# A change to a kernel

A Trainium2 kernel in Tile. Each change is traced through the code before it is run; then its result is given, and at the end why.

## The inputs

From the reference program:

~~~python
D_MODEL = 2048
BATCH = 1
SEQ = 256
DEPTH = 2
ATTN_WIDTH = D_MODEL // 2
DIFF_HEAD_DIM = 64
DIFF_HEADS = ATTN_WIDTH // (2 * DIFF_HEAD_DIM)
S5_WIDTH = D_MODEL // 2
S5_GROUP = 16
S5_GROUPS = S5_WIDTH // S5_GROUP
S5_STATE = 64
IN_WIDTH = 3 * ATTN_WIDTH + S5_WIDTH
MIX_WIDTH = ATTN_WIDTH + S5_WIDTH
Q_BLOCK = 128
RWKV_HEAD = 64
RWKV_HEADS = D_MODEL // RWKV_HEAD
DECAY_LORA = 96
AAA_LORA = 96
GATE_LORA = 256
D_FF = -(-8 * D_MODEL // (3 * 256)) * 256
N_EVEN = (DEPTH + 1) // 2
N_ODD = DEPTH // 2
RMS_EPS = 1e-6
GN_EPS = 64e-5
F32 = jnp.float32
kernel_name = "hybrid_diffattn_s5_rwkv7_sandwich"
~~~

The reference program's inputs, by name, type and shape:

~~~text
x: float32 [1, 256, 2048]
norm_gains: float32 [2, 4, 2048]
ev_w_in: float32 [1, 2048, 4096]
ev_lambda_qk: float32 [1, 4, 64]
ev_attn_subln: float32 [1, 128]
ev_s5_lambda_re: float32 [1, 64, 64]
ev_s5_lambda_im: float32 [1, 64, 64]
ev_s5_log_dt: float32 [1, 64]
ev_s5_b_re: float32 [1, 64, 64, 16]
ev_s5_b_im: float32 [1, 64, 64, 16]
ev_s5_c_re: float32 [1, 64, 16, 64]
ev_s5_c_im: float32 [1, 64, 16, 64]
ev_s5_d: float32 [1, 64, 16]
ev_s5_w_glu: float32 [1, 1024, 1024]
ev_w_out: float32 [1, 2048, 2048]
od_mu: float32 [1, 6, 2048]
od_w_r: float32 [1, 2048, 2048]
od_w_k: float32 [1, 2048, 2048]
od_w_v: float32 [1, 2048, 2048]
od_w0: float32 [1, 2048]
od_w1: float32 [1, 2048, 96]
od_w2: float32 [1, 96, 2048]
od_a0: float32 [1, 2048]
od_a1: float32 [1, 2048, 96]
od_a2: float32 [1, 96, 2048]
od_g1: float32 [1, 2048, 256]
od_g2: float32 [1, 256, 2048]
od_k_k: float32 [1, 2048]
od_k_a: float32 [1, 2048]
od_r_k: float32 [1, 32, 64]
od_ln_w: float32 [1, 2048]
od_ln_b: float32 [1, 2048]
od_w_o: float32 [1, 2048, 2048]
ffn_w_gate: float32 [2, 2048, 5632]
ffn_w_up: float32 [2, 2048, 5632]
ffn_w_down: float32 [2, 5632, 2048]
~~~

## The kernel

This version passes the check below. Parts that the changes do not touch are left out, as marked.

~~~python
import math
from contextlib import ExitStack, contextmanager
import numpy as np
import concourse.bass as bass
import concourse.tile as tile
from concourse import mybir
F32 = mybir.dt.float32
F32R = mybir.dt.float32r
BF16 = mybir.dt.bfloat16
I32 = mybir.dt.int32
AF = mybir.ActivationFunctionType
ALU = mybir.AluOpType
PSUM = bass.MemoryType.PSUM
DRAM = bass.MemoryType.DRAM
P = 128
T = 256
DM = 2048
KD = DM // P
DFF = 5632
KF = DFF // P
CB = 8
NBLK = 6208
GP = 4
NG = 16 // GP
C = 64
NC_ = T // C
LC = 32
# ... lines 28 to 43 left out
XP = 20000
SET = 0
OH = 5
# ... lines 47 to 53 stand in the diff
BE = "g"
NB = 1
GE = 'kr'
PG = 'r'
GW = True
SP = (1, 2, 3)
# ... lines 60 to 66 stand in the diff
def _const_global(i):
    ident = np.eye(P, dtype=np.float32)
    ones = np.ones((P, P), np.float32)
# ... lines 70 to 114 left out
def _layout(fn, i):
    parts = fn(i)
    arr = np.ascontiguousarray(np.concatenate([np.asarray(a, np.float32) for _, a in parts], 1))
    at, off = {}, 0
    for n, a in parts:
        at[n] = (off, a.shape[1])
# ... lines 121 to 168 left out
class Prog:
    def __init__(self, ctx, tc, d, layouts, dbg=None, stop=99):
# ... lines 171 to 173 left out
        self.strict, self.xw = False, []
        self.ahead = {}
        self.alias = {}
        E = ctx.enter_context
        self.cp = E(tc.tile_pool(name="cp", bufs=1))
        self.wp = E(tc.tile_pool(name="wp", bufs=3))
        self.sp = E(tc.tile_pool(name="sp", bufs=2))
# ... lines 181 to 184 left out
        self.order = []
        self.wcur = None
        with self.tc.high_priority(offset=50000):
# ... lines 188 to 205 left out
    def phase(self, name):
        with self.tc.tile_pool(name=name, bufs=2, reuse_waits="tile") as p:
# ... lines 208 to 210 left out
    def slot(self, tag, bufs, dt=F32, shape=None, pool=None):
        return (pool or self.pp).tile(shape or [P, 8, T], dt, tag=tag, name=self.nm(tag), bufs=bufs)
    def arr(self, tag, bufs, n, dt=F32, pool=None):
        ts = [self.slot(tag, bufs, dt, pool=pool) for _ in range(n // 8)]
        return [ts[k // 8][:, k % 8] for k in range(n)]
# ... lines 216 to 218 left out
    def xslots(self, dt=F32, shape=None):
        return self.slot("X", 2, dt, shape, self.sp)
# ... lines 221 to 226 left out
    def tmp(self, tag, shape=None, dt=F32):
        shape = shape or [P, T]
        n = math.prod(shape[1:])
        tag = self.alias.get(tag, tag)
        bufs, kb = self.TMP[tag]
        assert n <= kb * 256, (tag, shape)
        return (self.sp if tag in ("n", "ts") else self.pp).tile(shape, dt, tag=tag, name=self.nm(tag), bufs=bufs)
    def pg(self):
        return self.psg.tile([P, 512], F32, tag="pg", name=self.nm("pg"))
    def pa(self):
        return self.psa.tile([P, 512], F32, tag="pa", name=self.nm("pa"))
    def pb(self):
        return self.psb.tile([P, 512], F32, tag="pb", name=self.nm("pb"))
    def mm(self, out, lhsT, rhs, start=True, stop=True):
        self.pe(self.nc.tensor.matmul(out, lhsT, rhs, start=start, stop=stop))
    def warm(self, n):
        if n:
            w, ps = self.ident.bitcast(BF16), self.pa()
            for _ in range(n):
                self.pe(self.nc.tensor.matmul(ps[:, :T], w[:, :P], w, start=True, stop=True))
# ... lines 247 to 279 stand in the diff
        if zl is None:
            self.mm(o, self.block(w, k, m, True)[0], zh, start, stop)
            return
        h, l = self.block(w, k, m)
# ... lines 284 to 286 left out
    def n_outer(self, w, m, zH, zL=None, ks=None, ps=None, mid=None):
        self.lab(w + str(m // 4))
        ps = self.pg() if ps is None else ps
        ks = list(ks if ks is not None else range(len(zH)))
        for a, k in enumerate(ks):
            self.mmb(ps, w, k, m, zH[k], zL and zL[k], a == 0, a == len(ks) - 1)
            if mid and a == len(ks) * 3 // 4:
                mid()
        return ps[:, :T]
    def tile(self, w, m, zH, zL, ks=None):
        self.lab(w + str(m // 4))
        ps = self.pg()
        ks = list(ks if ks is not None else range(len(zH)))
        for a, k in enumerate(ks):
            self.lab(w + str(m // 4))
            self.mmb(ps, w, k, m, zH[k], zL[k], a == 0, a == len(ks) - 1)
            yield 1
        return ps[:, :T]
    def k_steps(self, wm, zH, zL=None, tags="gggaabbb"):
        pss = [getattr(self, "p" + tags[a])() for a in range(len(wm))]
        K = len(zH)
        self.lab(wm[0][0] + "k")
        for k in range(K):
            for (w, m), ps in zip(wm, pss):
                self.mmb(ps, w, k, m, zH[k], zL and zL[k], k == 0, k == K - 1)
            yield [p[:, :T] for p in pss]
    def k_outer(self, wm, zH, zL=None):
        for pss in self.k_steps(wm, zH, zL):
            pass
        return pss
    def hi(self):
        return self.tc.high_priority(offset=HP)
    def split(self, h, l, src, scale=None, lag=False):
        nc = self.nc
        if scale is None:
            nc.scalar.copy(h, src)
        else:
            nc.scalar.activation(h, src, AF.Copy, scale=scale)
        def rest():
            if scale is None:
                nc.vector.tensor_tensor(l, src, h.bitcast(F32), op=ALU.subtract)
            else:
                nc.vector.scalar_tensor_tensor(l, src, scale, h.bitcast(F32), op0=ALU.mult, op1=ALU.subtract)
        if lag:
            return rest
        rest()
    def rms_bc(self, acc, eps=1e-6, half=False, col=None, warm=(0, 0, 0)):
        nc = self.nc
        ps = self.pb()
        old, self.strict = self.strict, self.strict or warm[0] > 0
# ... lines 337 to 347 left out
        self.strict = old
        out = [pr]
        for f in sorted({1.0, half}, reverse=True) if half else []:
            R = self.tmp("n")
# ... lines 352 to 354 left out
    def spread(self, r2, warm=0):
# ... lines 356 to 362 left out
    def rms(self, ss, eps=1e-6):
        v = self.nc.vector
        s, ms, r = (self.tmp("ts", [P, 1]) for _ in range(3))
        v.tensor_reduce(s, ss, axis=mybir.AxisListType.X, op=ALU.add)
# ... lines 367 to 369 left out
    def rms_two(self, ss, msx, eps=1e-6):
        v, gp = self.nc.vector, self.nc.gpsimd
        s = self.tmp("ts", [P, 3])
        ms, r0, a, b, r1 = (self.tmp("ts", [P, 1]) for _ in range(5))
        v.tensor_reduce(s, ss, axis=mybir.AxisListType.X, op=ALU.add)
# ... lines 375 to 385 left out
    class Acc:
        def __init__(self, p):
            self.p, self.cur = p, []
        def add(self, src, last=False):
            p, nc = self.p, self.p.nc
            sq = p.tmp("n")
            nc.scalar.activation(sq, src, AF.Square)
            if self.cur and not last:
                nc.gpsimd.tensor_tensor(self.cur[0], self.cur[0], sq, op=ALU.add)
            else:
                self.cur.append(sq)
    def halves(self, slots):
        return [t.rearrange("p a b -> p (a b)") for t in slots]
    def load_x(self, src):
        x = self.halves([self.xslots() for _ in range(2)])
# ... lines 401 to 408 stand in the diff
    def wmm(self, ps, zh, zl, W, t, start, stop):
        ts, (h, l) = slice(t * P, t * P + P), W
# ... lines 411 to 465 stand in the diff
                for t in range(2):
                    if msx is None:
                        out.append(self.p.rms(self.ss[t][:, 0])[0])
                    else:
                        out.append(self.p.rms_two(self.ss[t], msx[t]))
            return out if msx is None else [list(a) for a in zip(*out)]
    def flip(self, ps, src):
        for i in range(src.shape[1] // P):
            self.pe(self.nc.tensor.transpose(ps[:, i * P:(i + 1) * P], src[:, i * P:(i + 1) * P], self.ident))
    def half(self, tiles, k, n, t):
        return tiles[k // 8][:, k % 8:k % 8 + n, t * P:(t + 1) * P]
    def dram(self, shape):
        n = self.nm("dr")
        return self.dp.tile(shape, F32, tag=n, name=n)
# ... lines 480 to 484 left out
    def exp_acc(self, x, n):
# ... lines 486 to 490 left out
        t2 = self.sm(n)
        v.tensor_scalar(t2, t, 12582912.0, None, op0=ALU.add)
        v.tensor_scalar(nf, t2, 12582912.0, None, op0=ALU.subtract)
# ... lines 494 to 516 left out
    def sincos(self, x, n):
# ... lines 518 to 520 left out
        t2 = self.sm(n)
        v.tensor_scalar(t2, t, 12582912.0, None, op0=ALU.add)
        v.tensor_scalar(nf, t2, 12582912.0, None, op0=ALU.subtract)
# ... lines 524 to 535 left out
        ps, pc = self.sm(n), self.sm(n)
# ... lines 537 to 542 left out
        v.scalar_tensor_tensor(s, ps, 1.0, q, op0=ALU.add, op1=ALU.mult)
# ... lines 544 to 550 left out
        for _ in range(2):
# ... lines 552 to 573 left out
    def lab(self, l):
        if hasattr(self.nc, "label"):
            self.nc.label = l
    def mid(self):
        return self.tc.high_priority(offset=MID)
    def even(self):
        nc, v, gp = self.nc, self.nc.vector, self.nc.gpsimd
        with self.phase("ev"):
# ... lines 582 to 605 left out
            mH, mL = self.arr("A", 2, 8, F32R), self.arr("A", 2, 8, F32R)
# ... lines 607 to 612 left out
            def s5():
                S = [S0, self.s5_tables(cf, 1)]
# ... lines 615 to 631 left out
            def main():
# ... lines 633 to 647 left out
                gH, gL = self.arr("Z", 4, 8, F32R), self.arr("Z", 4, 8, F32R)
                part = self.halves([self.slot("Z", 4) for _ in range(2)])
                yield from until(lambda: st["att"] >= OH)
                def first(n, nb=4):
                    pss = [self.pg(), self.pg()]
# ... lines 653 to 659 left out
                yield from first(12, 2)
                for m in range(8):
                    ps = yield from self.tile("glu", m, yH, yL)
                    with self.hi():
                        t, yg, o = self.tmp("t"), self.tmp("t"), self.tmp("t")
                        gp.tensor_tensor(yg, yH[m].bitcast(F32), yL[m].bitcast(F32), op=ALU.add)
                        nc.scalar.activation(t, ps, AF.Tanh, scale=0.5)
                        v.scalar_tensor_tensor(o, t, 1.0, yg, op0=ALU.add, op1=ALU.mult)
                        self.split(gH[m], gL[m], o, 0.5)
# ... lines 669 to 679 stand in the diff
            n = 0
            for d in main():
                n += d
# ... lines 683 to 689 stand in the diff
    def s5_setup(self, ce):
        nc, v = self.nc, self.nc.vector
        n = 32
        ldt, lre, lim = ce["ldt"], ce["lre"], ce["lim"]
        keep = self.slot("k", 1, shape=[P, 7, n])
        lr, phi, mag, sn, cs, fr, fi = (keep[:, i] for i in range(7))
# ... lines 696 to 704 left out
        nre, nim, den, t1, t2 = (self.sm(n) for _ in range(5))
        v.tensor_tensor(nre, mag, cs, op=ALU.mult)
        v.tensor_scalar(nre, nre, 1.0, None, op0=ALU.subtract)
        v.tensor_tensor(nim, mag, sn, op=ALU.mult)
        v.tensor_tensor(t1, lr, lr, op=ALU.mult)
        v.tensor_tensor(t2, lim, lim, op=ALU.mult)
        v.tensor_tensor(den, t1, t2, op=ALU.add)
# ... lines 712 to 720 left out
    def s5_tables(self, cf, qt):
        self.lab(f"s5t{qt}")
        nc, v, gp = self.nc, self.nc.vector, self.nc.gpsimd
        mag, sn, cs, fr, fi = cf
        NP = 8
        hs = slice(qt * NP, qt * NP + NP)
        S = self.slot("S", 2)
        flat = S.rearrange("p a b -> p (a b)")
        E = flat[:, 0:512].rearrange("p (j i s) -> p j i s", j=NP, i=2)
        M = flat[:, 512:1024].rearrange("p (j i s) -> p j i s", j=NP, i=2)
# ... lines 731 to 735 left out
        bc = lambda a, m: a[:, hs].unsqueeze(2).to_broadcast([P, NP, m])
# ... lines 737 to 760 left out
        gp.tensor_tensor(g, gE, bc(mag, 2), op=ALU.mult)
        w = [self.tmp("s", [P, NP, LC]) for i in range(4)]
        gp.tensor_tensor(w[0], Ec, bc(fr, LC), op=ALU.mult)
        gp.tensor_tensor(w[1], Es, bc(fi, LC), op=ALU.mult)
        gp.tensor_tensor(w[2], Ec, bc(fi, LC), op=ALU.mult)
        gp.tensor_tensor(w[3], Es, bc(fr, LC), op=ALU.mult)
# ... lines 767 to 775 left out
    def s5_in(self, S, qt, u):
        self.lab(f"s5i{qt}")
        nc, v, gp = self.nc, self.nc.vector, self.nc.gpsimd
        NP, M = 8, S["M"]
# ... lines 780 to 851 left out
    def attn_setup(self, ce):
# ... lines 853 to 859 left out
        keep = self.slot("lam", 1, shape=[P, 3])
# ... lines 861 to 866 left out
    def attn(self, ce, lam, h, q, k, vt, oH, oL, st):
# ... lines 868 to 874 left out
        pss = [self.pa(), self.pa()]
# ... lines 876 to 880 left out
        for qt in range(2):
            nk = P * (qt + 1)
            sc = self.tmp("t2", [P, 2, T])
            mx, nm, ss, rs, r1 = (self.tmp("ts", [P, 2]) for _ in range(5))
# ... lines 885 to 905 left out
        po = self.pb()
# ... lines 907 to 910 left out
        on = self.tmp("t")
# ... lines 912 to 916 left out
        for s in range(2):
            nc.scalar.activation(on[:, s * P:s * P + P], po[:, s * P:s * P + P], AF.Copy, scale=r2[:, s:s + 1])
        yield LA3
        self.lab(f"att{h}")
        pt2 = self.pb()
        for s in range(2):
            self.pe(nc.tensor.transpose(pt2[:, s * P:s * P + P], on[:, s * P:s * P + P], self.ident))
        self.split(oH, oL, pt2[:, :T], sub8)
    def ffn(self, x, l, macc):
        nc, v, gp = self.nc, self.nc.vector, self.nc.gpsimd
# ... lines 927 to 934 stand in the diff
                self.lab("stage")
                cs = slice(k * P, (k + n) * P)
                xp, xg = x[t][:, cs], m[t][:, cs]
                with self.hi():
                    v.scalar_tensor_tensor(xp, xg, R0[t], xp, op0=ALU.mult, op1=ALU.add)
                    eng.tensor_tensor(xg, xp, g, op=ALU.mult)
                    ps = self.pa()
                    self.flip(ps, xg)
                    pv = ps[:, :n * P].rearrange("p (a b) -> p a b", b=P)
                    self.split(self.half(sH, k, n, t), self.half(sL, k, n, t), pv)
                if k % 4 + n == 4:
# ... lines 946 to 970 stand in the diff
                    r, ms = self.rms(sx[t])
                    h = self.tmp("ts", [P, 1])
                    v.tensor_scalar(h, r, 0.5, None, op0=ALU.mult)
                    R.append(r), Rh.append(h), msx.append(ms)
            xs = [self.dram([P, DM]) for _ in range(2)]
            for t in range(2):
# ... lines 977 to 983 stand in the diff
                    with self.hi():
                        a, b = self.tmp("e", [P, 512]), self.tmp("e", [P, 512])
                        nc.scalar.activation(a, g[t], AF.Tanh, scale=Rh[t])
                        v.scalar_tensor_tensor(a, a, 1.0, g[t], op0=ALU.add, op1=ALU.mult)
                        nc.scalar.activation(b, u[t], AF.Copy, scale=Rh[t])
                        v.scalar_tensor_tensor(a, a, R[t], b, op0=ALU.mult, op1=ALU.mult)
                    todo.append((s, t, a))
            def flips():
                while todo:
                    s, t, a = todo.pop(0)
                    self.lab("flips")
                    with self.hi():
                        ps = self.pa()
# ... lines 997 to 1021 stand in the diff
    def mix_consts(self):
        v = self.nc.vector
        w = self.tmp("n")[:, :2 * 6 * KD].rearrange("p (a i k) -> p a i k", a=2, k=KD)
        mu, mu1 = w[:, 0], w[:, 1]
        self.nc.sync.dma_start(mu, self.d["cm"].rearrange("p (i k) -> p i k", k=KD))
        v.tensor_scalar(mu1, mu, -1.0, 1.0, op0=ALU.mult, op1=ALU.add)
        o = (4 * 1 + 0) * KD
        v.tensor_tensor(w.rearrange("p a i k -> p (a i) k"), w.rearrange("p a i k -> p (a i) k"),
                        self.gains[:, o:o + KD].unsqueeze(1).to_broadcast([P, 12, KD]), op=ALU.mult)
        self.mu = [a.rearrange("p i k -> p (i k)") for a in (mu, mu1)]
    def rwkv(self, x, macc):
# ... lines 1033 to 1044 stand in the diff
        return x, macc
    def rwkv_consts(self, co):
        v = self.nc.vector
# ... lines 1048 to 1071 left out
    def rwkv_keys(self, co, po, xs, x, m, R0, R1):
        nc, v, gp = self.nc, self.nc.vector, self.nc.gpsimd
        hs = [self.slot("H", 4) for _ in range(2)]
        h = [hs[k // 8][:, k % 8] for k in range(KD)]
        mu, mu1 = self.mu
        def mix1(j, k, t, pool=False):
            i = slice(j * KD + k, j * KD + k + 1)
            nc.scalar.activation(t[:, 1:], h[k][:, :T - 1], AF.Copy, scale=mu[:, i])
            gp.memset(t[:, 0:1], 0.0)
            if pool:
                u = self.tmp("m")
                nc.scalar.activation(u, h[k], AF.Copy, scale=mu1[:, i])
                gp.tensor_tensor(t, t, u, op=ALU.add)
            else:
                v.scalar_tensor_tensor(t, h[k], mu1[:, i], t, op0=ALU.mult, op1=ALU.add)
        def mix(j, HL, k):
# ... lines 1088 to 1124 stand in the diff
            for k in range(KD):
                mix1(j, k, H[k], k in MP[n])
            for i in range(2 if n == 2 else 1):
                ps = self.n_outer(w, i, H)
                t = self.tmp("m")
                if n == 2:
                    nc.scalar.activation(t, ps, AF.Tanh, scale=0.5)
                    v.tensor_scalar(t, t, 0.5, 0.5, op0=ALU.mult, op1=ALU.add)
                elif n == 0:
# ... lines 1134 to 1140 left out
        for j in range(NR, 16):
            if j == KM:
                kk = mixes(2)
            evac_r(j, self.n_outer("wr", j, *rr))
        Vs = self.xslots(shape=[P, 2, 2, 512])
        for j in range(16):
            if j % 2 == 0:
                gw = [(w, k, m) for m in (j, j + 1) for w, k in (("w2", 0), ("a2", 0), ("g2", 0), ("g2", 1))]
                gw = [self.block(*a, pool=GW) for a in gw]
                E = self.slot("H", 4, shape=[P, 2, NC_, 2, 2, C])
                E = [self.gates(co, hid, j + i, Rd[j + i], gw[4 * i:], E[:, i]) for i in range(2)]
# ... lines 1152 to 1158 stand in the diff
            if j == I1:
                with self.mid():
                    list(self.inverse2(co, po, 0, iv))
        if I1 > 15:
            with self.mid():
                list(self.inverse2(co, po, 0, iv))
        for _ in self.values(vv, 0, Vs[:, 0]):
            pass
        with self.mid():
            co["iv"] = self.inverse(co, po, 1)
        return vv, Vs
    def gates(self, co, hid, j, Rd, gw, E):
        nc, v, gp = self.nc, self.nc.vector, self.nc.gpsimd
        g, p = j // GP, j % GP
        col = lambda n: co[n][:, j:j + 1]
# ... lines 1174 to 1180 stand in the diff
        lora(ps[:, :T], gw[0], 0, True, True)
        lora(ps[:, T:], gw[1], 1, True, True)
        ld, ta, Pv, iv = (self.tmp("m") for _ in range(4))
        with self.hi():
            nc.scalar.activation(ld, ps[:, :T], AF.Tanh, scale=0.5, bias=col("w0h"))
            nc.scalar.activation(ta, ps[:, T:], AF.Tanh, scale=0.5, bias=col("a0h"))
# ... lines 1187 to 1190 left out
        nc.scalar.activation(iv, ld, AF.Exp, scale=-1.0)
# ... lines 1192 to 1195 left out
        nc.scalar.activation(kf, ta, AF.Identity, scale=col("hka"), bias=col("oka"))
# ... lines 1197 to 1202 left out
        ps = self.pb()
# ... lines 1204 to 1210 left out
    def pair(self, co, kk, j, E):
        nc, v = self.nc, self.nc.vector
        g, p, hf, j8 = j // GP, j % GP, j // 8, j % 8
        col = lambda n: co[n][:, j:j + 1]
        ch = lambda a: a.rearrange("p (c s) -> p c s", c=NC_)
        E, rk = E
        ps = self.n_outer("wk", j, *kk)
        self.lab(f"pair{j}")
        k = self.tmp("KR")
        with self.hi():
            nc.scalar.copy(k, ps)
        sq = self.tmp("m")
        nc.scalar.activation(sq, k, AF.Square, scale=col("k_k"))
        for i in range(2):
            o = E[:, :, i, 0]
            v.scalar_tensor_tensor(o, ch(k), col("k_k"), o, op0=ALU.mult, op1=ALU.mult)
        (nc.gpsimd if "k" in PG else v).tensor_tensor(E[:, :, 1, 1], ch(k), E[:, :, 1, 1], op=ALU.mult)
        (nc.gpsimd if "r" in PG else v).tensor_tensor(rk, rk, k, op=ALU.mult)
        nc.sync.dma_start(co["CH"][g][:, :, :, p].rearrange("p c a b t -> p (c a) (b t)"),
                          E.rearrange("p c a b t -> p (c a) (b t)"))
        ps = self.pa()
        for c_ in range(NC_):
            self.mm(ps[0:C, c_:2 * NC_:NC_], sq[:, c_ * C:(c_ + 1) * C], co["ind"])
        for t_ in range(2):
            self.mm(ps[:, 8 + 2 * t_:10 + 2 * t_], rk[:, t_ * P:(t_ + 1) * P], co["ind"])
        d = co["d"][0:C, hf, j8 * 8:j8 * 8 + 8]
        v.tensor_scalar(d, ps[0:C, 0:8], 1e-24, None, op0=ALU.max)
        v.reciprocal(d, d)
        v.tensor_copy(co["bon"][:, j].rearrange("p t h -> p (t h)"), ps[:, 8:12])
        ak = self.tmp("ak", [P, 2, NC_, C])
        bd = co["bd"][j % len(co["bd"])]
        for h in range(2):
            hr = slice(64 * h, 64 * h + 64)
            if BE == "a":
                nc.scalar.copy(bd[hr, :, h], E[hr, :, 0, 0])
            else:
                nc.gpsimd.tensor_copy(bd[hr, :, h], E[hr, :, 0, 0])
        ps = self.pa().rearrange("p (c h t) -> p c h t", c=NC_, h=2)
        for c_ in range(NC_):
            self.mm(ps[:, c_], E[:, c_, 1].rearrange("p b t -> p (b t)"), bd[:, c_].rearrange("p h t -> p (h t)"))
        v.tensor_tensor(ak, ps.rearrange("p c h t -> p h c t"),
                        co["mask"][:, :C].unsqueeze(1).unsqueeze(1).to_broadcast([P, 2, NC_, C]), op=ALU.mult)
        nc.sync.dma_start(co["AK"][hf][:, j8 * 8:j8 * 8 + 8], ak.rearrange("p h c t -> p (h c) t"))
    def inverse(self, co, po, hf):
# ... lines 1255 to 1257 left out
        tile_ = lambda: self.slot("XI", 2, shape=[P, 1024], pool=po)
        B = 32
        X, XT = tile_(), tile_()
        Xv, XTv = (a.rearrange("p (a b) -> p a b", b=B) for a in (X, XT))
        ps = self.pb()
# ... lines 1263 to 1269 left out
        v.tensor_tensor(Xv, Xv, dl.unsqueeze(2).to_broadcast([P, B, B]), op=ALU.mult)
# ... lines 1271 to 1285 left out
    def inverse2(self, co, po, hf, Td):
# ... lines 1287 to 1289 left out
        B = 32
        A, W = (self.slot("XI", 2, shape=[P, 2, 16, B], pool=po) for _ in range(2))
# ... lines 1292 to 1298 left out
        ps = self.pb()
# ... lines 1300 to 1306 left out
        ps = self.pb()
# ... lines 1308 to 1315 left out
    def values(self, vv, g, V, w="wv", col=None, wait=None, st=None):
        zH, zL = vv
        pss = [self.pg(), self.pg()]
# ... lines 1319 to 1327 left out
        if wait:
            yield from wait()
# ... lines 1330 to 1338 left out
    def rwkv_values(self, co, po, vv):
        nc, v, gp = self.nc, self.nc.vector, self.nc.gpsimd
        vv, Vs = vv
        oT = []
# ... lines 1343 to 1347 left out
        part = self.halves([self.xslots(), self.mslots()])
# ... lines 1349 to 1366 left out
        self.strict = STRICT
        with self.mid():
            cur = self.chunk_in(co, 0, 0, V)
        late = []
        def end():
            with self.mid():
                self.finish2(co, *late.pop(0)[1])
            done[0] += 1
        fill(FI)
# ... lines 1376 to 1382 stand in the diff
            nxt = None
            if s + 1 < NG * NC_:
                nxt = lambda: self.chunk_in(co, (s + 1) // NC_, (s + 1) % NC_, V)
# ... lines 1386 to 1388 left out
            if late and late[0][0] <= s - LAG:
                end()
            if c % 2:
                with self.mid():
                    late.append((s, self.finish(co, g, c // 2, Y, V[g], cur) + (oT[g],)))
            cur = nxt
        fill(FE)
        while late:
            end()
# ... lines 1398 to 1413 stand in the diff
                    if g == 0:
# ... lines 1415 to 1420 stand in the diff
        hf, NH, x0 = g // 2, 2 * GP, (g % 2) * 2 * GP
        hr = [slice(0, 64), slice(64, 128)]
        ix = lambda a: a.rearrange("p (x c) t -> p x c t", c=NC_)
        Tt = self.tmp("T", [C, NH, C])
        nc.sync.dma_start(Tt, ix(co["Tf"][hf])[:, x0:x0 + NH, c])
        CH = self.tmp("CH", [P, 2, GP, 2, C])
        nc.sync.dma_start(CH, co["CH"][g][:, c])
        QB, VB = co["QB"][(g * NC_ + c) % 2], co["VB"][(g * NC_ + c) % 2]
        MV = self.tmp("MV", [P, GP, 2, C])
        e = 64 * (c % 2)
        vs = Vs[g][e:e + 64, c // 2].rearrange("p (j h i) -> p j h i", h=2, i=C)
        ak = ix(co["AK"][hf])[64:P, x0:x0 + NH, c].rearrange("t (j h) s -> t j h s", h=2)
# ... lines 1433 to 1436 left out
        ps = self.pa()
        for p in range(GP):
            self.mm(ps[:, p * P:(p + 1) * P], CH[:, 1, p].rearrange("p b t -> p (b t)"), QB[:, p].rearrange("p h t -> p (h t)"))
        MU = self.tmp("MU", [C, GP, 2, C])
# ... lines 1441 to 1463 left out
    def chunk(self, co, g, c, I, nxt, fill, i2):
# ... lines 1465 to 1467 left out
        S, CH, MU, uv, tk = co["S"], I["CH"], I["MU"], I["uv"], I["tk"]
        hd = lambda a: a.rearrange("p (x i) -> p x i", i=C)
        xs = [slice(x * C, x * C + C) for x in range(NH)]
        with self.mid():
# ... lines 1472 to 1479 left out
            gs = self.tmp("gs", [P, 512])
# ... lines 1481 to 1520 left out
        nc, v, gp = self.nc, self.nc.vector, self.nc.gpsimd
        NH, ln = 2 * GP, I["ln"]
        hd = lambda a: a.rearrange("p (x i) -> p x i", i=C)
        bc = lambda a: a.unsqueeze(2).to_broadcast([P, NH, C])
        sm = lambda: self.tmp("fs", [P, NH])
        su, va, rs = sm(), sm(), sm()
# ... lines 1527 to 1533 left out
        v.tensor_tensor(hd(Y), hd(Y), bc(su), op=ALU.subtract)
# ... lines 1535 to 1538 left out
        v.tensor_tensor(hd(Y), hd(Y), bc(rs), op=ALU.mult)
# ... lines 1540 to 1545 left out
        ps = self.pa()
# ... lines 1547 to 1559 left out
        m, R, _ = macc
# ... lines 1561 to 1591 left out
~~~

## The check

Each version is built for the chip and then run in the instruction-level simulator with its race detector on. The run must end, and the outputs must be finite and agree with the reference within bounds. A version can fail by a data race, a semaphore race, a deadlock, NaN or inf, wrong values, a read of memory that it has not written, or a refusal by the build. The simulator fills memory that was never written with NaN and refuses most reads of bytes that still belong to an earlier tile. Tile gives a tile its slot at its first write; tiles of one tag take their slots in the order in which the code first writes them, while other ready work may be reordered; a deadlock over slots is found when the kernel is built.

## Change 1, to the kernel above

~~~diff
--- before.py
+++ after.py
@@ -47,7 +47,7 @@
 F1, F2, F3 = 5, 7, 9
 NW = DM // 512
 NF = DFF // 512
-LATE = 4
+LO0, LO1, LW, LD = 8, 12, 16, 12
 TR = 6
 MP = ((1, 4, 7, 10, 13), (1, 4, 7, 10, 13), (1, 4, 7, 10, 13))
 NR = 7
@@ -60,7 +60,6 @@
 L0, LI, LS, LO, LA0, LA1, LA2, LA3 = 78, 6, 28, 4, 2, 28, 8, 15
 SEQ = (("v", 0), ("q", 0), ("u", 4), ("u", 5), ("q", 1), ("q", 2), ("u", 6), ("u", 7), ("q", 3), ("q", 4), ("v", 1),
        ("q", 5), ("q", 6), ("q", 7))
-W1, W2, W3 = 20, 20, 20
 def _cols(v):
     v = np.asarray(v, np.float32).reshape(-1)
     return np.ascontiguousarray(v.reshape(-1, P).T)
@@ -247,33 +246,46 @@
     def pe(self, ins):
         if self.strict:
             self.tc.keep_in_program_order(ins)
-    def chunk_load(self, c, raw=False, hp=None, pool=False):
+    def home(self, t):
+        if isinstance(t, tuple):
+            if t[0] == "CH":
+                return [self.slot(*t, F32R, [P, CB * P]) for _ in range(2)]
+            t = self.slot(*t, F32R, pool=t[0] == "MA" and self.po or None)
+        t = t.rearrange("p a b -> p (a b)")
+        return [t[:, :CB * P], t[:, CB * P:]]
+    def chunk_load(self, c, raw=False, hp=None, pool=False, home=None):
         nc = self.nc
         with self.tc.high_priority(offset=HP if hp is None else hp):
             r = self.wp.tile([P, CB * P], F32, tag="wr", name=f"wr{c}")
             nc.sync.dma_start(r, self.d["wst"][c])
             if raw:
                 return (r,)
-            h = self.wp.tile([P, CB * P], F32R, tag="wh", name=f"wh{c}")
-            l = self.wp.tile([P, CB * P], F32R, tag="wl", name=f"wl{c}")
+            if home is not None:
+                h, l = self.home(home)
+            else:
+                h = self.wp.tile([P, CB * P], F32R, tag="wh", name=f"wh{c}")
+                l = self.wp.tile([P, CB * P], F32R, tag="wl", name=f"wl{c}")
             nc.scalar.copy(h, r)
-            (nc.gpsimd if pool else nc.vector).tensor_tensor(l, r, h.bitcast(F32), op=ALU.subtract)
+            n = 2 if pool == 2 else 1
+            for i in range(n):
+                cs = slice(i * CB * P // n, (i + 1) * CB * P // n)
+                (nc.gpsimd if pool else nc.vector).tensor_tensor(l[:, cs], r[:, cs], h[:, cs].bitcast(F32), op=ALU.subtract)
             return (h, l)
-    def block(self, w, k, m, raw=False, pool=False):
+    def block(self, w, k, m, raw=False, pool=False, home=None):
         b = len(self.order)
         self.order.append((w, k, m))
         nc = self.nc
         if b % CB == 0:
             c = b // CB
-            self.wcur = self.ahead.pop(c, None) or self.chunk_load(c, raw, pool=pool)
+            self.wcur = self.ahead.pop(c, None) or self.chunk_load(c, raw, pool=pool, home=home)
         assert len(self.wcur) == (1 if raw else 2)
         s = slice((b % CB) * P, (b % CB) * P + P)
         return tuple(t[:, s] for t in self.wcur)
-    def blocks(self, w, k, m, n=4):
+    def blocks(self, w, k, m, n=4, pool=False, home=None):
         o = len(self.order) % CB * P
         assert o + n * P <= CB * P
         for i in range(n):
-            self.block(w, k, m + i)
+            self.block(w, k, m + i, pool=pool, home=home)
         return tuple(t[:, o:o + n * P] for t in self.wcur)
     def mmb(self, ps, w, k, m, zh, zl, start, stop):
         o = ps[:, :T]
@@ -401,8 +413,8 @@
         for t in range(2):
             self.nc.sync.dma_start(x[t], src[t])
         return x
-    def gain_row(self, l, j, c, n=512):
-        t = self.tmp("gr", [P, n])
+    def gain_row(self, l, j, c, n=512, tag="gr"):
+        t = self.tmp(tag, [P, n])
         o = (3 * l + j - 1) * DM + c
         self.nc.sync.dma_start(t, self.d["cr"][:, o:o + n])
         return t
@@ -411,55 +423,74 @@
         self.mm(ps, zh[:, ts], h, start, False)
         self.mm(ps, zh[:, ts], l, False, False)
         self.mm(ps, zl[:, ts], h, False, stop)
-    def wide(self, w, n, zH, zL, ks, pss, nb=4, late=0, hook=None, first=True, last=True):
-        ks, held = list(ks), []
+    def wide(self, w, n, zH, zL, ks, pss, nb=4, hook=None, first=True, last=True):
+        ks = list(ks)
         o = [ps[:, :nb * P] for ps in pss]
         for a, k in enumerate(ks):
             self.lab(w)
             W = self.blocks(w, k, n, nb)
-            f, e = first and a == 0, last and a == len(ks) - 1
-            if a >= len(ks) - late:
-                held.append((k, W, f, e))
-                continue
             for t in range(2):
-                self.wmm(o[t], zH[k], zL[k], W, t, f, e)
+                self.wmm(o[t], zH[k], zL[k], W, t, first and a == 0, last and a == len(ks) - 1)
                 yield nb / 2
             if hook and a == TR:
                 hook()
-        for t in range(2):
-            for k, W, f, e in held:
-                self.lab(w)
-                self.wmm(o[t], zH[k], zL[k], W, t, f, e)
-                yield nb / 2
+    def skew(self, w, zH, zL, steps, late, homes=(), pre=None, post=None):
+        held, homes = [], list(homes)
+        def piece(t, a, W):
+            k, n, o, f, e = steps[a]
+            if pre:
+                pre(t, a)
+            self.lab(w)
+            self.wmm(o[t], zH[k], zL[k], W, t, f, e)
+            if e and post:
+                post(t, n, o[t])
+        for a, (k, n, *_) in enumerate(steps):
+            keep = a >= len(steps) - late
+            home = homes.pop(0) if keep and homes and len(self.order) % CB == 0 else (None, False)
+            self.lab(w)
+            W = self.blocks(w, k, n, home=home[0], pool=home[1])
+            piece(0, a, W)
+            yield 2
+            if keep:
+                held.append((a, W))
+            else:
+                piece(1, a, W)
+                yield 2
+        for a, W in held:
+            piece(1, a, W)
+            yield 2
     def run(self, steps):
         for _ in steps:
             pass
     class Out:
         def __init__(self, p, m, l, j, n=NW, xs=None):
-            self.p, self.m, self.l, self.j, self.xs, self.i = p, m, l, j, xs, 0
+            self.p, self.m, self.l, self.j, self.xs, self.g = p, m, l, j, xs, {}
             self.ss = [p.sp.tile([P, 3, n], F32, tag=f"ss{t}", name=p.nm("ss"), bufs=1) for t in range(2)]
-        def add(self, pss, c, n=512, part=None, last=False):
-            p, nc = self.p, self.p.nc
+        def add(self, pss, i, part=None):
+            for t in range(2):
+                self.half(t, i, pss[t], part)
+        def half(self, t, i, ps, part=None, last=False):
+            p, nc, cs = self.p, self.p.nc, slice(i * 512, i * 512 + 512)
             v, gp = nc.vector, nc.gpsimd
-            g, cs = p.gain_row(self.l, self.j, c, n), slice(c, c + n)
-            for t in range(2):
-                ss, m, ps = self.ss[t][:, :, self.i:self.i + 1], self.m[t][:, cs], pss[t][:, :n]
-                junk = lambda: p.tmp("j", [P, n])
-                xt = None
-                if self.xs is not None:
-                    xt = p.tmp("xt", [P, n])
-                    nc.sync.dma_start(xt, self.xs[t][:, cs])
-                with p.hi():
-                    if part is not None:
-                        v.tensor_tensor(m, ps, part[t][:, cs], op=ALU.add)
-                        ps = m
-                    nc.scalar.activation(junk(), ps, AF.Square, accum_out=ss[:, 0])
-                    (gp if part is not None and not last else v).tensor_tensor(m, ps, g, op=ALU.mult)
-                    if xt is not None:
-                        (v if last else gp).tensor_tensor(xt, xt, m, op=ALU.mult)
-                        nc.scalar.activation(junk(), m, AF.Square, accum_out=ss[:, 2])
-                        nc.scalar.activation(junk(), xt, AF.Copy, scale=2.0, accum_out=ss[:, 1])
-            self.i += 1
+            if i not in self.g:
+                self.g[i] = p.gain_row(self.l, self.j, i * 512)
+            g = self.g[i]
+            ss, m = self.ss[t][:, :, i:i + 1], self.m[t][:, cs]
+            junk = lambda: p.tmp("j", [P, 512])
+            xt = None
+            if self.xs is not None:
+                xt = p.tmp("xt", [P, 512])
+                nc.sync.dma_start(xt, self.xs[t][:, cs])
+            with p.hi():
+                if part is not None:
+                    v.tensor_tensor(m, ps, part[t][:, cs], op=ALU.add)
+                    ps = m
+                nc.scalar.activation(junk(), ps, AF.Square, accum_out=ss[:, 0])
+                (gp if part is not None and not last else v).tensor_tensor(m, ps, g, op=ALU.mult)
+                if xt is not None:
+                    (v if last else gp).tensor_tensor(xt, xt, m, op=ALU.mult)
+                    nc.scalar.activation(junk(), m, AF.Square, accum_out=ss[:, 2])
+                    nc.scalar.activation(junk(), xt, AF.Copy, scale=2.0, accum_out=ss[:, 1])
         def R(self, msx=None):
             out = []
             with self.p.hi():
@@ -669,11 +700,14 @@
                 yield from first(14, 2)
                 yield from until(lambda: st["att"] == 8)
                 out = Prog.Out(self, self.halves([self.mslots() for _ in range(2)]), 0, 1)
-                for n in range(NW):
+                ks = range(OH, 16)
+                for n in range(NW - 1):
                     pss = [self.pg(), self.pg()]
-                    e = n == NW - 1
-                    yield from self.wide("out", 4 * n, mH + gH, mL + gL, range(OH, 16), pss, late=LATE if e else 0)
-                    out.add(pss, n * 512, part=part, last=e)
+                    yield from self.wide("out", 4 * n, mH + gH, mL + gL, ks, pss)
+                    out.add(pss, n, part)
+                pss = [self.pg(), self.pg()]
+                yield from self.skew("out", mH + gH, mL + gL, [(k, 4 * NW - 4, pss, k == OH, k == 15) for k in ks], LO0,
+                                     [(("S", 2), False)], post=lambda t, n, ps: out.half(t, NW - 1, ps, part, True))
                 st["out"] = out
             sides = [[0, att()], [L0, s5()]]
             self.strict = STRICT
@@ -683,7 +717,6 @@
                 for side in sides:
                     while side[0] <= n:
                         side[0] = n + next(side[1], 1e9)
-            self.warm(W1)
             self.strict = False
             self.alias = {}
             return st["out"].m, st["out"].R(), None
@@ -927,8 +960,13 @@
         m, R0, _ = macc
         gw, uw, dw = f"gate{l}", f"up{l}", f"down{l}"
         with self.phase(f"ffn{l}"):
+            pa, gs = self.slot("PA", 4, F32R), []
+            for q in range(4):
+                with self.tc.high_priority(offset=XP):
+                    gs.append(self.gain_row(l, 2, q * 512, tag="e"))
             sH, sL = ([self.slot("Z", 4, F32R) for _ in range(2)] for _ in range(2))
             zH, zL = ([s[k // 8][:, k % 8] for k in range(KD)] for s in (sH, sL))
+            pb = self.slot("PB", 3, F32R)
             sx = [self.sp.tile([P, NW], F32, tag=f"sx{t}", name=self.nm("sx"), bufs=1) for t in range(2)]
             self.strict = True
             def stage(t, k, n, g, eng):
@@ -946,25 +984,25 @@
                     q = k // 4
                     nc.scalar.activation(self.tmp("j", [P, 512]), x[t][:, q * 512:(q + 1) * 512], AF.Square,
                                          accum_out=sx[t][:, q:q + 1])
-            pss = [[self.pg(), self.pb()] for _ in range(3)]
-            grp = [(gw, 0), (uw, 0), (gw, 4)]
-            g = self.gain_row(l, 2, 0)
-            for t in range(2):
-                for k, n in ((0, 1), (1, 3)):
-                    stage(t, k, n, g[:, k * P:(k + n) * P], v)
-                if t == 0:
-                    held = [self.blocks(gw, k, 0) for k in range(4)]
-                for k in range(4):
-                    self.lab(gw)
-                    self.wmm(pss[0][t], zH[k], zL[k], held[k], t, k == 0, False)
-            for q in range(4):
-                for i, (w, c) in enumerate(grp):
-                    if i and q < 3:
-                        if i == 1:
-                            g = self.gain_row(l, 2, (q + 1) * 512)
-                        stage(i - 1, 4 * q + 4, 4, g, gp)
-                    if q or i:
-                        self.run(self.wide(w, c, zH, zL, range(4 * q, 4 * q + 4), pss[i], first=q == 0, last=q == 3))
+            def quad(t, q, eng=gp):
+                stage(t, 4 * q, 4, gs[q], eng)
+            def pre(t, a):
+                if (t, a) == (0, 0):
+                    stage(0, 0, 1, gs[0][:, :P], v)
+                    stage(0, 1, 3, gs[0][:, P:], v)
+                    quad(0, 1)
+                elif (t, a) in ((0, 4), (0, 8)):
+                    quad(0, a // 4 + 1)
+                elif (t, a) == (0, 10):
+                    quad(1, 0, v)
+                elif (t, a) in ((1, 0), (1, 4), (1, 8)):
+                    quad(1, a // 4 + 1)
+            g, u = [self.pg(), self.pb()], [self.pg(), self.pb()]
+            steps = [(k, 0, g, k == 0, False) for k in range(LO1)]
+            self.run(self.skew(gw, zH, zL, steps, LO1, [(("PC", 2), False), (("PC", 2), 2), (None, False), (None, 2), (pa, False),
+                                                        (pb, 2)], pre))
+            self.run(self.wide(gw, 0, zH, zL, range(LO1, KD), g, first=False))
+            self.run(self.wide(uw, 0, zH, zL, range(KD), u))
             R, Rh, msx = [], [], []
             with self.hi():
                 for t in range(2):
@@ -977,7 +1015,7 @@
                 nc.sync.dma_start(xs[t][:], x[t])
             pH, pL, todo = [], [], []
             def pair(i, g, u):
-                s = self.slot("PP", 9, F32R) if i < 9 else self.xslots(F32R)
+                s = self.xslots(F32R) if i > 8 else self.slot(*(("PA", 4) if i < 4 else ("PB", 3) if i < 7 else ("PC", 2)), F32R)
                 pH.extend(s[:, q] for q in range(4))
                 pL.extend(s[:, 4 + q] for q in range(4))
                 for t in range(2):
@@ -997,25 +1035,25 @@
                         self.flip(ps, a)
                         ts = slice(t * P, t * P + P)
                         self.split(s[:, 0:4, ts], s[:, 4:8, ts], ps.rearrange("p (a b) -> p a b", b=P))
-            g = pss[2]
-            pair(0, *pss[:2])
+            pair(0, g, u)
             for i in range(1, NF):
-                if i > 1:
-                    g = [self.pg(), self.pb()]
-                    self.run(self.wide(gw, 4 * i, zH, zL, range(KD), g, hook=flips))
-                u = [self.pg(), self.pb()]
+                g, u = [self.pg(), self.pb()], [self.pg(), self.pb()]
+                self.run(self.wide(gw, 4 * i, zH, zL, range(KD), g, hook=flips))
                 self.run(self.wide(uw, 4 * i, zH, zL, range(KD), u, hook=flips))
                 pair(i, g, u)
             if l == 0:
                 self.mix_consts()
             out = Prog.Out(self, self.halves([self.mslots() for _ in range(2)]), l, 3, xs=None if l else xs)
-            for n in range(NW):
-                o, e = [self.pg(), self.pb()], n == NW - 1
-                ks = list(range(36, KF)) + list(range(36)) if e else range(KF)
-                self.run(self.wide(dw, 4 * n, pH, pL, ks, o, late=LATE if e else 0, hook=flips))
-                out.add(o, n * 512, last=e)
+            for n in range(NW - 1):
+                o = [self.pg(), self.pb()]
+                self.run(self.wide(dw, 4 * n, pH, pL, range(KF), o, hook=flips))
+                out.add(o, n)
+            o = [self.pg(), self.pb()]
+            ks = [*range(20), *range(36, KF), *range(32, 36), *range(20, 32)]
+            steps = [(k, 4 * NW - 4, o, k == ks[0], k == ks[-1]) for k in ks]
+            homes = [(("Z", 4), False)] * 3 if l else [(("PA", 4), False)] * 4
+            self.run(self.skew(dw, pH, pL, steps, LD, homes, post=lambda t, n, ps: out.half(t, NW - 1, ps, last=True)))
             x = self.load_x([a[:] for a in xs])
-            self.warm(W3 if l else W2)
             self.strict = False
             R = out.R(None if l else msx)
             return x, (out.m, R, None) if l else (out.m, *R)
@@ -1033,12 +1071,13 @@
         nc, v, gp = self.nc, self.nc.vector, self.nc.gpsimd
         m, R0, R1 = macc
         with self.phase("od") as po:
+            self.po = po
             with self.phase("odb"):
                 xs = [self.dram([P, DM]) for _ in range(2)]
                 co = {}
                 vv = self.rwkv_keys(co, po, xs, x, m, R0, R1)
             with self.phase("odc"):
-                self.alias = {"gr": "G", "j": "gs"}
+                self.alias = {"gr": "ft", "j": "T"}
                 macc = self.rwkv_values(co, po, vv)
                 self.alias = {}
             x = self.load_x([a[:] for a in xs])
@@ -1088,37 +1127,80 @@
             t = self.tmp("m")
             mix1(j, k, t)
             self.split(HL[0][k], HL[1][k], t)
-        def mixes(j):
-            HL = self.arr("MX", 8, 16, F32R, po), self.arr("MX", 8, 16, F32R, po)
+        def mixes(j, tag="MA"):
+            HL = self.arr(tag, 4, 16, F32R, po), self.arr(tag, 4, 16, F32R, po)
             for k in range(KD):
                 mix(j, HL, k)
             return HL
-        mx = lambda: self.arr("MX", 8, 16, F32, po)
-        rr = self.arr("MX", 8, 16, F32R, po), self.arr("MX", 8, 16, F32R, po)
-        steps = self.k_steps([("wr", a) for a in range(NR)], *rr)
-        for q in range(4):
-            cs = slice(q * 512, q * 512 + 512)
+        mx = lambda: self.arr("MA", 4, 16, F32, po)
+        homes = [(None, False)] + [(("MA", 4), 2 * (i % 2)) for i in range(4)] + [(None, 2), (None, False), (None, 2)]
+        ma = self.slot("MA", 4, F32R, pool=po)
+        homes[1] = ma, False
+        rs = [[self.slot("MB", 4, F32R, pool=po) for _ in range(2)] for _ in range(2)]
+        rr = tuple([s[k // 8][:, k % 8] for k in range(KD)] for s in rs)
+        def quad(t, q):
+            self.lab("mix")
+            cs, b, e = slice(q * 512, q * 512 + 512), t * P, t * P + P
+            xq, mq = x[t][:, cs], m[t][:, cs]
+            with self.hi():
+                v.scalar_tensor_tensor(xq, mq, R0[t], xq, op0=ALU.mult, op1=ALU.add)
+                if t == 0 and q == 0:
+                    v.tensor_scalar(mq, xq, R1[t], None, op0=ALU.mult)
+                else:
+                    nc.scalar.activation(mq, xq, AF.Copy, scale=R1[t])
+                ps = self.pb()
+                self.flip(ps, mq)
+                k = 4 * q
+                hq = hs[k // 8][:, k % 8:k % 8 + 4]
+                nc.scalar.copy(hq[:, :, b:e], ps.rearrange("p (a b) -> p a b", b=P))
+                w = self.slot("XI", 2, shape=[P, 2, 4, P], pool=po)
+                t1, t2 = w[:, 0], w[:, 1]
+                bc = lambda a, n: a[:, k:k + 4].unsqueeze(2).to_broadcast([P, 4, n])
+                if t:
+                    gp.tensor_tensor(t1, hq[:, :, b - 1:e - 1], bc(mu, P), op=ALU.mult)
+                else:
+                    gp.memset(t1[:, :, 0:1], 0.0)
+                    gp.tensor_tensor(t1[:, :, 1:], hq[:, :, 0:P - 1], bc(mu, P - 1), op=ALU.mult)
+                v.tensor_tensor(t2, hq[:, :, b:e], bc(mu1, P), op=ALU.mult)
+                v.tensor_tensor(t2, t2, t1, op=ALU.add)
+                self.split(self.half(rs[0], k, 4, t), self.half(rs[1], k, 4, t), t2)
+        def pre(t, a):
+            if (t, a) == (0, 0):
+                quad(0, 0)
+                quad(0, 1)
+            elif (t, a) in ((0, 4), (0, 8)):
+                quad(0, a // 4 + 1)
+            elif (t, a) == (0, 14):
+                quad(1, 0)
+            elif (t, a) in ((1, 0), (1, 4), (1, 8)):
+                quad(1, a // 4 + 1)
+        r4 = self.dram([P, 4, T])
+        def turn():
             for t in range(2):
+                ps = self.pa()
+                self.flip(ps, rt[t])
+                d = self.tmp("ak", [P, 4, P])
                 with self.hi():
-                    v.scalar_tensor_tensor(x[t][:, cs], m[t][:, cs], R0[t], x[t][:, cs], op0=ALU.mult, op1=ALU.add)
-                    v.tensor_scalar(m[t][:, cs], x[t][:, cs], R1[t], None, op0=ALU.mult)
-                    ps = self.pb()
-                    self.flip(ps, m[t][:, cs])
-                    nc.scalar.copy(self.half(hs, 4 * q, 4, t), ps.rearrange("p (a b) -> p a b", b=P))
-            for k in range(4 * q, 4 * q + 4):
-                with self.hi():
-                    mix(0, rr, k)
-                rs = next(steps)
+                    nc.scalar.copy(d, ps.rearrange("p (a b) -> p a b", b=P))
+                nc.sync.dma_start(r4[:, :, t * P:(t + 1) * P], d)
+        self.strict = True
+        pss = [self.pg(), self.pg()]
+        self.run(self.skew("wr", *rr, [(k, 0, pss, k == 0, k == KD - 1) for k in range(KD)], LW, homes, pre))
+        rt = [self.tmp("ak", [P, 512]) for _ in range(2)]
+        for t in range(2):
+            with self.hi():
+                nc.scalar.copy(rt[t], pss[t])
+        self.strict = False
         for t in range(2):
             nc.sync.dma_start(xs[t][:], x[t])
-        Rd = [self.dram([P, T]) for _ in range(16)]
+        Rd = [r4[:, j] for j in range(4)] + [self.dram([P, T])[:] for _ in range(12)]
         def evac_r(j, ps):
             t = self.tmp("KR")
             with self.hi():
                 nc.scalar.copy(t, ps)
-            nc.sync.dma_start(Rd[j][:], t)
-        for j in range(NR):
-            evac_r(j, rs[j])
+            nc.sync.dma_start(Rd[j], t)
+        for j in range(4, NR):
+            evac_r(j, self.n_outer("wr", j, *rr, mid=turn if j == 4 else None))
         hid = self.xslots(F32R)
         for n, w, j in ((2, "g1", 5), (1, "a1", 4), (0, "w1", 1)):
             H = mx()
@@ -1152,7 +1234,7 @@
             with self.tc.high_priority(offset=PM):
                 self.pair(co, kk, j, E[j % 2])
             if j == VM:
-                vv = mixes(3)
+                vv = mixes(3, "MB")
             if j == I0:
                 with self.mid():
                     iv = self.inverse(co, po, 0)
@@ -1174,7 +1256,7 @@
         ch = lambda a: a.rearrange("p (c s) -> p c s", c=NC_)
         self.lab(f"gates{j}")
         r = self.tmp("r")
-        nc.sync.dma_start(r, Rd[:])
+        nc.sync.dma_start(r, Rd)
         ps = self.pb()
         lora = lambda o, w, i, a, b: (self.mm(o, w[0], hid[:, i], a, False), self.mm(o, w[0], hid[:, 4 + i], False, False),
                                       self.mm(o, w[1], hid[:, i], False, b))
@@ -1376,7 +1458,7 @@
         for s in range(NG * NC_):
             g, c = s // NC_, s % NC_
             if c == 0:
-                oT.append(self.slot("MX", 8, F32R, pool=po))
+                oT.append(self.slot("MA", 4, F32R, pool=po))
             cur["Y"] = self.tmp("Y", [P, 512]) if c % 2 == 0 else Y
             Y = cur["Y"]
             i2 = self.inverse2(co, po, 1, co["iv"]) if s == S2 else None
@@ -1398,16 +1480,16 @@
         fill(1000)
         out = Prog.Out(self, [self.halves([self.mslots()])[0], part[1]], 1, 1)
         self.run(self.wo(oT, NG - 1, part, out))
-        self.warm(W2)
         self.strict = False
         return out.m, out.R(), None
     def wo(self, oT, g, part, out=None):
         zH, zL = ({g * GP + p: oT[g][:, a + p] for p in range(GP)} for a in (0, GP))
-        for n in range(NW):
+        ks = range(g * GP, g * GP + GP)
+        for n in range(NW - 2 if out else NW):
             pss, cs = [self.pg(), self.pg()], slice(n * 512, n * 512 + 512)
-            yield from self.wide("wo", 4 * n, zH, zL, range(g * GP, g * GP + GP), pss, late=LATE)
+            yield from self.wide("wo", 4 * n, zH, zL, ks, pss)
             if out:
-                out.add(pss, n * 512, part=part, last=n == NW - 1)
+                out.add(pss, n, part)
                 continue
             with self.hi():
                 for t in range(2):
@@ -1415,6 +1497,13 @@
                         self.nc.scalar.copy(part[t][:, cs], pss[t])
                     else:
                         self.nc.vector.tensor_tensor(part[t][:, cs], pss[t], part[t][:, cs], op=ALU.add)
+        if out:
+            steps = []
+            for n in (NW - 2, NW - 1):
+                pss = [self.pg(), self.pb()]
+                steps += [(k, 4 * n, pss, k == ks[0], k == ks[-1]) for k in ks]
+            yield from self.skew("wo", zH, zL, steps, len(steps), [(("CH", 2), False)],
+                                 post=lambda t, n, ps: out.half(t, n // 4, ps, part, n // 4 == NW - 1))
     def chunk_in(self, co, g, c, Vs):
         self.lab(f"pre{g}")
         nc, v = self.nc, self.nc.vector
~~~

### Trace

1. Hunks in order.
- Constants: `LATE`, `W1..W3` go; `LO0, LO1, LW, LD = 8, 12, 16, 12` arrive.
- `home`, `chunk_load`, `block`, `blocks`: a weight chunk's `h, l` may be placed in a given slot in place of `wp` tags `wh`, `wl`; the subtract may be split in two.
- `gain_row`: a tag argument.
- `wide` loses `late`; `skew` is new: the t=0 products of the late steps come first, their weights are held, and the t=1 products follow.
- `Out.add` splits into `half(t, i, ...)`, with gain rows kept in `self.g`.
- Even layer: last n through `skew`, one home `("S", 2)`.
- FFN: tags PA 4, PB 3, PC 2 replace PP 9; four gain rows under tag `e`; gate group 0 through `skew`; the last down group through `skew`.
- RWKV: `self.po`, aliases to `ft` and `T`, MX 8 becomes MA 4 and MB 4; `wr` columns 0..3 through `skew`; `r4` DRAM and `turn`.
- `wo`: last two n through one `skew`, home `("CH", 2)`.

2. What does a held chunk cost? A chunk is `CB = 8` blocks, and `blocks(w, k, n)` takes four, so one chunk serves two steps. In `skew`, `held.append((a, W))` keeps the views, and `piece(1, a, W)` runs only after the whole first loop. A chunk without a home sits in `wh` and `wl` of `wp`, which is `bufs=3` with no override at the `self.wp.tile` calls. At most three homeless chunks can therefore be live. Each `skew` call is to be counted against three.

3. Even layer. `ks = range(OH, 16)` has 11 steps, and `late` is 8, so a = 3..10 are held. The three earlier groups use 3 x 44 = 132 blocks, so if the first starts on a boundary the last starts at 4 modulo 8. Step 0 then uses the tail of a chunk, a = 1, 2 a fresh one, and boundaries fall at a = 3, 5, 7, 9: four held chunks. One goes to an S slot, three to `wh`. The count is exactly three. The S tables' readers come earlier, since `glu` consumes every y before this point. It fits.

4. FFN gate. `LO1 = 12` steps make six chunks: PC, PC, `wh`, `wh`, `pa`, `pb`. Two stay in `wh`, leaving a third slot for the following `wide`. PA later takes `pa` and pairs 0..3, five tiles over four slots; the fifth waits for `piece(1, 9)`, which precedes all pairs. PB (`pb`, then pairs 4..6) and PC (two homes, then pairs 7, 8) close the same way.

5. Four gain rows under tag `e` are alive together. The buffer count of `e` is in `TMP`, which is left out, so nothing is concluded.

6. Down, last group. `ks` is 0..19, 36..43, 32..35, 20..31; 44 steps, the last twelve held, so a = 32..43, k = 20..31. Six chunks. For l = 0 four take PA and two `wh`; for l = 1 three take Z and three `wh`. The PA pairs hold k 0..15, whose last reads are steps 0..15, both halves at once, so the PA slots free before step 32. Pairs 9 and 10 (k 36..43) in X are read at steps 20..27, before `load_x`. Z holds the FFN inputs, finished with the last `up` group. Fits, at most three.

7. `wo`. Eight steps, all held, make four chunks: the first in two CH tiles of [P, 1024], three in `wh`. Two gain rows are open at once under alias `ft`. Even with one buffer, `half(1, 2)` needs nothing from the multiply in `half(0, 3)`, so the row could turn over. The sizes and counts of `ft` and `T` are left out.

8. RWKV `wr`. The call is `self.skew("wr", *rr, [... for k in range(KD)], LW, homes, pre)`, with `KD = 2048 // 128 = 16` and `LW = 16`. `keep = a >= 16 - 16` holds from a = 0: all sixteen steps are held. 16 x 4 = 64 blocks are eight chunks, opened at a = 0, 2, ..., 14. The homes are `[(None, False)]`, four MA entries, then `[(None, 2), (None, False), (None, 2)]`: eight entries. `homes[1] = ma, False` replaces one MA entry and adds none. By chunk:
- chunk 0, a = 0, 1: `wh`
- chunks 1..4, a = 2..9: the four MA slots
- chunk 5, a = 10, 11: `wh`
- chunk 6, a = 12, 13: `wh`
- chunk 7, a = 14, 15: `wh`

Four chunks are in `wh`, against three slots.

9. Can chunk 0 leave before chunk 7 is written? Its readers are `piece(0, 0)`, `piece(0, 1)`, `piece(1, 0)`, `piece(1, 1)`. The last two are emitted after `piece(0, 15)`. Chunk 7's first write, `nc.scalar.copy(h, r)`, needs the slot of chunk 0, the oldest `wh` tile. `piece(0, 14)` reads chunk 7. So chunk 7 waits for `piece(1, 1)`.

10. Could the scheduler put `piece(1, 0)` and `piece(1, 1)` before `piece(0, 14)`? They write a different PSUM tile, `pss[1]`, so data alone would allow it; their inputs come from `quad(1, 0)`, emitted through `pre` at (0, 14) before that product. But `self.strict = True` stands just before this `run`, and `mm` goes through `pe`, which calls `self.tc.keep_in_program_order(ins)`. The transposes in `flip` pass the same way. Program order puts `piece(0, 14)` and `piece(0, 15)` ahead of `piece(1, 0)`. The cycle is chunk 7's `h` waits for the release of chunk 0, the release waits for `piece(1, 1)`, that waits for `piece(0, 14)` in order, and that waits for chunk 7.

11. Could the prefetch dictionary break it? `self.ahead.pop(c, None) or self.chunk_load(...)` only moves a load earlier; a visible `chunk_load` without a home still takes `wh`. The code that fills `ahead` is left out, and nothing printed shows it placing chunk 0 or 5..7 elsewhere. A start off the chunk boundary does not help: the first steps would then read an already open chunk and eight further boundaries would still touch `wh` at least as often.

12. Remaining places, briefly. `MB` first holds `rs`, then `mixes(3, "MB")` after the `wr` reads; order is fine. MA serves the four homes, the `mx` arrays, `kk` and `oT` in sequence. `r4` columns are written by `turn`'s DMAs and read through `Rd[0..3]`, a dependency Tile tracks. In `quad`, t = 1 reads column `b - 1`, written by `quad(0, q)` earlier. The `gp` operands there are SBUF only, in line with the Trainium skill's PSUM page, where GpSimd has no PSUM access. `t1` column 0 is set by `memset`. No fault here.

13. Weighing. The only certain finding is the fourth `wh` and `wl` tile in the `wr` skew, on any schedule that keeps the strict PE order. Buffer counts in `TMP` might refuse the build, but that is only possible. Forecast: the build should find a deadlock over the `wh` slots in the RWKV `wr` group, before any run.

Verdict before the run: it deadlocks (chance of passing: 7 in 100).

### Result

The version deadlocked.

~~~text
DeadlockException: Deadlock detected!
Tile MA1110_10870 (needed by I-10873, InstMemset from kernel.py::1119) is waiting for a slot of tag 'MA' of pool 'od' (bufs=4); all of that tag's slots are held by MA1058_10376, MA1070_10438, MA1073_10465, MA1074_10476.
Tile wr378_10742 (needed by I-10743, InstDMACopy from kernel.py::260) is waiting for a slot of tag 'wr' of pool 'wp' (bufs=3); all of that tag's slots are held by wr375_10526, wr376_10662, wr377_10692.
Tile H1259_12394 (needed by I-12414, InstMemset from kernel.py::1274) is waiting for a slot of tag 'H' of pool 'odb' (bufs=4); all of that tag's slots are held by H1056_10374, H1057_10375, H1193_11860, H1226_12127.
Tile wh375_10528 (needed by I-10530, InstTensorCopy from kernel.py::268) is waiting for a slot of tag 'wh' of pool 'wp' (bufs=3); all of that tag's slots are held by wh368_10386, wh373_10503, wh374_10516.
Tile M1152_11170 (needed by I-11171, InstMemset from kernel.py::1108) is waiting for a slot of tag 'M' of pool 'sp' (bufs=2); all of that tag's slots are held by M1139_11151, M987_8640.
If the tiles on a line above must be live at the same time, raise bufs= for their tag or give some of them another tag.
  line 1673, in kernel: with tile.TileContext(nc, schedule_with_timeline_sim=True) as tc, ExitStack() as ctx:
~~~

## Trying a fix

Step 8 found this fault: `wh375` is chunk 7, and `wh368`, `wh373`, `wh374` are chunks 0, 5, 6. Chunk 7 needs a home outside `wp`; tag `H` of `odb` has four slots, only two held by `hs`.

~~~diff
--- before.py
+++ after.py
@@ -1134,5 +1134,5 @@
             return HL
         mx = lambda: self.arr("MA", 4, 16, F32, po)
-        homes = [(None, False)] + [(("MA", 4), 2 * (i % 2)) for i in range(4)] + [(None, 2), (None, False), (None, 2)]
+        homes = [(None, False)] + [(("MA", 4), 2 * (i % 2)) for i in range(4)] + [(None, 2), (None, False), (("H", 4), 2)]
         ma = self.slot("MA", 4, F32R, pool=po)
         homes[1] = ma, False
~~~

Three chunks remain in `wh`, matching three buffers. An `H` slot holds 2048 values per partition, enough for both halves. `hs` is first written at steps 0 and 8, before chunk 7; the gate tiles `E` come later and can wait for its last product. No buffer is added. The main risk is a later fault that this deadlock hid, in `wo` or the second FFN, where left-out counts matter. Chance of passing: 77 in 100.

The patched version passed the check.

The run confirms that the patched version passes the check; it was not run on a chip. The patch cures the fault and keeps all sixteen `wr` steps held. It gives up one free `H` slot, so a gate tile waits for the last product of chunk 7. In the forecast, "at steps 0 and 8" is wrong: `quad(0, 2)` first writes the second `hs` tile at step 4, still before chunk 7.

## Why change 1 failed

The rule comes from the strict order in the code and from `bufs=3`: chunks that must stay live until a second pass may not outnumber the slots of their tag. Before the change, the first seven `wr` columns went through `k_steps`, which read each block at once and held nothing over, and `wide` held at most its last `LATE = 4` steps.

On a chip. The build stops while the instructions are being ordered, so no program exists and nothing reaches a chip.

The trace in hindsight. Steps 8 to 10 decided it, and they hold. Step 11 left open what fills `ahead`; the message agrees with the chunks placed as counted.

Steps 5 and 7 left the buffer counts of `e`, `ft` and `T` open, and step 13 kept a refusal over `TMP` as possible. The patched version keeps those uses and passes, so they do not stop its build. The three-slot counts in steps 3, 6 and 7 also stand in the patched version.

To carry over. When a change holds weight chunks across a loop for a second pass in fixed program order, count the chunks held in each tag against that tag's `bufs`, with the real trip count and block alignment, for each call.
